# A change to a kernel

A Trainium2 kernel in raw Bass. Each change is traced through the code before it is run; then its result is given, and at the end why.

## The inputs

From the reference program:

~~~python
D_MODEL = 1024
BATCH = 1
SEQ = 256
DEPTH = 1
DEC_BATCH = 8
DEC_SEQ = 4
PAST_LEN = 2048
PAGE_SIZE = 128
D_MIX = D_MODEL
GLA_WIDTH = D_MIX // 2
GLA_HEADS = 4
GLA_DV = GLA_WIDTH // GLA_HEADS
GLA_KDIM = GLA_WIDTH // 2
GLA_DK = GLA_KDIM // GLA_HEADS
GLA_LOWRANK = 16
GLA_NORMALIZER = 16.0
HGRN_WIDTH = D_MIX - GLA_WIDTH
HGRN_EXPAND = 128
HGRN_HEADS = HGRN_WIDTH // HGRN_EXPAND
HGRN_DK = HGRN_EXPAND
HGRN_FDIM = HGRN_HEADS * HGRN_DK
HGRN_DV = HGRN_WIDTH // HGRN_HEADS
D_IN = 2 * GLA_KDIM + 2 * GLA_WIDTH + GLA_LOWRANK + 2 * HGRN_FDIM + 2 * HGRN_WIDTH
CHUNK = 64
N_EXPERTS = 32
TOP_K = 4
D_FF = D_MODEL
SWIGLU_LIMIT = 7.0
SWIGLU_ALPHA = 1.702
MOE_BLOCK = 128
PLE_DIM = 256
EPS = 1e-6
kernel_name = 'hymba_gla_hgrn2_moe_ple_step'
_drawn_inputs = setup_inputs
def setup_inputs(seed: int = 0) -> dict:
    key = jax.random.key(seed)
    ks = jax.random.split(key, 25)
    f32 = jnp.float32
    def nrm(k, shape, scale):
        return jax.random.normal(k, shape, f32) * scale
    return {
        'x_prompt': nrm(ks[0], (BATCH, SEQ, D_MODEL), 1.0),
        'x_sample': nrm(ks[1], (DEC_BATCH, DEC_SEQ, D_MODEL), 1.0),
        'p_prompt': nrm(ks[2], (DEPTH, BATCH, SEQ, PLE_DIM), 1.0),
        'p_sample': nrm(ks[3], (DEPTH, DEC_BATCH, DEC_SEQ, PLE_DIM), 1.0),
        'state_gla': nrm(ks[4], (DEPTH, DEC_BATCH, GLA_HEADS, GLA_DK, GLA_DV), 0.5),
        'state_hgrn': nrm(ks[5], (DEPTH, DEC_BATCH, HGRN_HEADS, HGRN_DK, HGRN_DV), 0.5),
        'g_mix': 1.0 + nrm(ks[6], (DEPTH, D_MODEL), 0.1),
        'w_in': nrm(ks[7], (DEPTH, D_MODEL, D_IN), D_MODEL ** -0.5),
        'w_gk2': nrm(ks[8], (DEPTH, GLA_LOWRANK, GLA_KDIM), GLA_LOWRANK ** -0.5),
        'b_gk2': nrm(ks[9], (DEPTH, GLA_KDIM), 0.1),
        'gn_gla': 1.0 + nrm(ks[10], (DEPTH, GLA_DV), 0.1),
        'lb_logits': nrm(ks[11], (DEPTH + 1, HGRN_FDIM), 0.1),
        'gn_hgrn': 1.0 + nrm(ks[12], (DEPTH, HGRN_DV), 0.1),
        'w_out': nrm(ks[13], (DEPTH, D_MIX, D_MODEL), D_MIX ** -0.5),
        'g_ffn': 1.0 + nrm(ks[14], (DEPTH, D_MODEL), 0.1),
        'w_router': nrm(ks[15], (DEPTH, D_MODEL, N_EXPERTS), D_MODEL ** -0.5),
        'b_router': nrm(ks[16], (DEPTH, N_EXPERTS), 0.01),
        'w_gu': nrm(ks[17], (DEPTH, N_EXPERTS, D_MODEL, 2 * D_FF), D_MODEL ** -0.5),
        'b_gu': nrm(ks[18], (DEPTH, N_EXPERTS, 2 * D_FF), 0.02),
        'w_dn': nrm(ks[19], (DEPTH, N_EXPERTS, D_FF, D_MODEL), D_FF ** -0.5),
        'b_dn': nrm(ks[20], (DEPTH, N_EXPERTS, D_MODEL), 0.02),
        'g_ple': 1.0 + nrm(ks[21], (DEPTH, D_MODEL), 0.1),
        'w_ple_gate': nrm(ks[22], (DEPTH, D_MODEL, D_MODEL), D_MODEL ** -0.5),
        'w_ple_proj': nrm(ks[23], (DEPTH, PLE_DIM, D_MODEL), PLE_DIM ** -0.5),
        'g_final': 1.0 + nrm(ks[24], (D_MODEL,), 0.1),
    }
def setup_inputs(seed=0):
    import zlib
    import numpy as np
    out = dict(_drawn_inputs(seed))
    spreads = {}
    factors = {'b_gu': 6.013, 'b_dn': 6.925, 'g_ple': 3.56}
    for name, (base, spread) in spreads.items():
        noise = np.random.default_rng([zlib.crc32(name.encode()), seed]).standard_normal(out[name].shape)
        drawn = base * np.exp(spread * noise) if base else spread * noise
        out[name] = __import__('jax').numpy.asarray(drawn.astype(out[name].dtype))
    for name, factor in factors.items():
        out[name] = (out[name] * factor).astype(out[name].dtype)
    return out
~~~

## The kernel

This version passes the check below. Parts that the changes do not touch are left out, as marked.

~~~python
from contextlib import ExitStack
import concourse.bass as bass
from concourse import mybir
F32 = mybir.dt.float32
I32 = mybir.dt.int32
U32 = mybir.dt.uint32
ALU = mybir.AluOpType
ACT = mybir.ActivationFunctionType
AX_X = mybir.AxisListType.X
P = 128
BANK = 512
EPS = 1e-6
SLOTS = 64
# ... lines 14 to 20 left out
    def add(self, ins):
        self.n += 1
        ins.then_inc(self.sem, 1)
    def wait(self):
        self.eng.wait_ge(self.sem, self.base + self.n)
def build(nc, io, out):
    D = io["x_prompt"].shape[2]
    L = io["x_prompt"].shape[1]
    SB, SL = io["x_sample"].shape[:2]
    S = SB * SL
    T = L + S
    E = io["w_router"].shape[2]
    FF = io["w_dn"].shape[2]
    PLE = io["w_ple_proj"].shape[1]
    GH, GK, GV = io["state_gla"].shape[2:]
    HH, HK, HV = io["state_hgrn"].shape[2:]
    RANK = io["w_gk2"].shape[1]
    KD = D // P
    KF = FF // P
    TT = L // P
    NT = TT + 1
    NCH = L // CHUNK
    PAIRS = GH * GK // P
    HEADS = GH + HH
    KU = PAIRS + HH
    TOPK = 4
    BLOCKS = -(-T // SLOTS)
    assert GV == HV == HK == P and GK * 2 == P and L == TT * P and S == 32 and BANK >= T
    assert TT == 2 and HEADS == KD == SB == 8
    tiles = [(t * P, P) for t in range(TT)] + [(L, S)]
    G = 4
# ... lines 52 to 60 left out
    NG = len(group_cols)
    Z_Q1, Z_K1, Z_Q2, Z_F2, Z_V, Z_I2, Z_G1, Z_G2 = 0, 2, 4, 8, 12, 16, 20, 24
    NZ = NG * G
    WSLOTS = 4
# ... lines 65 to 67 left out
    with ExitStack() as ctx:
# ... lines 69 to 112 left out
        wst = sb("wst", [P, WSLOTS, KD, P])
        blk = wst[:].rearrange("p a b c -> p (a b c)")
        bc = KD * SLOTS
        gbuf, ubuf, sbuf, hidT, xrow, yrow = (blk[:, i * bc:(i + 1) * bc] for i in range(6))
        y2 = [blk[:, (4 + 2 * i) * bc:(6 + 2 * i) * bc] for i in range(2)]
        assert 8 * bc <= WSLOTS * KD * P and KF == KD and bc == BANK == D // 2 == FF // 2
        tok = sb("tok", [P, NT, D])
        hT = sb("hT", [P, KD, T])
        aT = sb("aT", [P, KD, T])
        acc = sb("acc", [P, KD, T])
        s0 = sb("s0", [P, 2, SB, P])
        QUAD = 4
        assert E % QUAD == 0 and KD * QUAD * SLOTS <= min(KD * T, 2 * SB * P)
        xsT = [v[:, 0:KD * QUAD * SLOTS].rearrange("p (c x s) -> p c x s", c=KD, x=QUAD)
               for v in (aT[:].rearrange("p c t -> p (c t)"), s0[:].rearrange("p i b v -> p (i b v)"))]
        xsel = aT[:].rearrange("p c t -> p (c t)")[:, 0:bc]
        selT1 = aT[:].rearrange("p c t -> p (c t)")[:, bc:bc + T]
# ... lines 130 to 132 left out
        smp_tmp = acc[:, GH:KD, :].rearrange("p c t -> p (c t)")[:, 0:SB * P].rearrange("p (b v) -> p b v", b=SB)
        smp = sb("smp", [P, 2, P])
        smask = sb("smask", [P, SB])
        squares = tok[:].rearrange("p t d -> p (t d)")[:, 0:KD * T].rearrange("p (c t) -> p c t", t=T)
        pgt = blk[:, 0:2 * T].rearrange("p (i t) -> p i t", t=T)
        fin = blk[:, 2 * T:(2 + KD) * T].rearrange("p (c t) -> p c t", t=T)
        vmask = sb("vmask", [P, 2, SB, P])
        v_smp = tok[:, TT, 0:2 * P].rearrange("p (i v) -> p i v", i=2)
# ... lines 141 to 151 stand in the diff
        iota_i = ring[:, 0:BLOCKS * SLOTS].bitcast(I32)
        iota1 = sb("iota1", [P, BLOCKS * SLOTS])
        eps = sb("eps", [P, 1])
        NV = 4 * KD + PAIRS + 2 * HH + 2
        vec_rows = sb("vec_rows", [NV, P])
# ... lines 157 to 166 left out
        b_rt = sb("b_rt", [P, E])
        bgu = sb("bgu", [P, 2 * FF])
        b_dn = bgu[E:2 * E, 0:D]
        gateT = bgu[E:2 * E, D:D + T]
        ehot = sb("ehot", [P, SLOTS])
        pT = sb("pT", [P, PLE // P, T])
        w_pp = sb("w_pp", [P, PLE // P, D])
        logit = sb("logit", [P, NT, E])
# ... lines 175 to 177 left out
        pk = sb("pk", [P, NT, TOPK])
# ... lines 179 to 181 left out
        onehot, gated = (selg[:].rearrange("p t x s -> p (t x s)")[:, i * NT * TOPK * E:(i + 1) * NT * TOPK * E]
                         .rearrange("p (t k e) -> p t k e", t=NT, k=TOPK) for i in range(2))
        gate_e = sb("gate_e", [P, NT, E])
        memb = sb("memb", [P, NT, E])
        rankp = sb("rankp", [P, NT, E])
        cnt_f = sb("cnt_f", [1, E + 1])
        cnt_i = sb("cnt_i", [1, E + 1], I32)
        sel = sb("sel", [P, NT, QUAD, SLOTS])
        selT = sb("selT", [P, T])
        ps = ctx.enter_context(nc.psum_tensor("ps", [P, 8, BANK], F32))
# ... lines 192 to 205 left out
        bgu_loaded = sem("bgu_loaded")
        bdn_loaded = sem("bdn_loaded")
        gateT_done = sem("gateT_done")
        gateT_copied = sem("gateT_copied")
        sq_ready = sem("sq_ready")
        ss_ready = sem("ss_ready")
        act_link = sem("act_link")
        rinv_ready = sem("rinv_ready")
# ... lines 214 to 219 left out
        w_loaded = [sem(f"w_loaded{i}") for i in range(WSLOTS)]
# ... lines 221 to 246 left out
        o_ready = sem("o_ready")
# ... lines 248 to 260 left out
        h_ready = sem("h_ready")
        lgs_ready = sem("lgs_ready")
        rc_done = sem("rc_done")
        rc_copied = sem("rc_copied")
# ... lines 265 to 271 left out
        xn_done = sem("xn_done")
        xn_copied = sem("xn_copied")
        lg_done = sem("lg_done")
        pk_ready = sem("pk_ready")
        gate_done = sem("gate_done")
        pk_exp = sem("pk_exp")
        memb_ready = sem("memb_ready")
        rank_done = sem("rank_done")
        cnt_ready = sem("cnt_ready")
        u_loaded = [sem(f"u_loaded{i}") for i in range(UNITS + 2)]
        u_used = sem("u_used")
        sel_ready = sem("sel_ready")
        selg_ready = sem("selg_ready")
        ehot_ready = sem("ehot_ready")
        tok_zeroed = sem("tok_zeroed")
        rows_zeroed = sem("rows_zeroed")
# ... lines 288 to 324 left out
        block = ctx.enter_context(nc.Block())
        LOOP_G = 5
        LATE = LOOP_G * G
        SQ_LAST = 1 + KD + KD // 2
        SUM_BANK = (7, 0, 7)
# ... lines 330 to 335 stand in the diff
        PAIRS_E = E // 2
        CB_ALL = (PAIRS_E - 1) * (KD // 2)
        U_ALL = E * UNITS
        def unit_src(e, c):
# ... lines 340 to 345 left out
        slots.append(acc[:].rearrange("p c t -> p (c t)")[:, 0:UCOLS])
        V_SLOT, A_SLOT = UNITS, UNITS + 1
        PP0 = E - KD
        slot_of, before, turn = [], [], []
# ... lines 350 to 358 left out
        last_use = {i: u for u, i in enumerate(slot_of)}
# ... lines 360 to 370 left out
        def most_rows(eng):
            eng.wait_ge(cnt_ready, 1)
            return eng.value_load(cnt_i[0:1, E:E + 1], min_val=0, max_val=T)
        def overflow_blocks(eng, most, body, after=None):
# ... lines 375 to 386 left out
        def _(sp):
            cols = [(io["w_in"], c0 + j * P) for c0 in group_cols for j in range(G)]
            cols += [(io["w_out"], j * P) for j in range(KD)]
            def load_cols(i):
                w, c0 = cols[i]
                if i >= WSLOTS:
# ... lines 393 to 395 left out
                    else:
                        sp.wait_ge(h_done, last - NZ + 1)
                sp.dma_start(wst[:, i % WSLOTS], w[0, :, c0:c0 + P].rearrange("(c p) n -> p c n", p=P)) \
                    .then_inc(w_loaded[i % WSLOTS], 16)
# ... lines 400 to 405 left out
            for i in range(LATE + G):
                load_cols(i)
                if i == G:
                    sp.wait_ge(bgu_loaded, 16)
                    sp.dma_start(b_dn, io["b_dn"][0]).then_inc(bdn_loaded, 16)
# ... lines 411 to 413 left out
            sp.wait_ge(att_done, HEADS)
# ... lines 415 to 434 left out
            sp.wait_ge(o_ready, HEADS)
# ... lines 436 to 471 left out
        def _(pool):
# ... lines 473 to 504 left out
            for j in range(4):
                pool.dma_start(smask[j * S:(j + 1) * S, :], seqmask[:]).then_inc(smask_loaded, 16)
            pool.tensor_copy(maski[:], maskf).then_inc(consts_ready, 1)
            pool.wait_ge(consts_ready, 6)
            for j in range(1, 4):
                pool.dma_start(maski[j * S:(j + 1) * S, P:P + S], maski[0:S, P:P + S]).then_inc(smask_loaded, 16)
            pool.tensor_copy(iota1[:], iota_i).then_inc(consts_ready, 1)
# ... lines 512 to 515 left out
            pool.memset(rankp[:], 0.0).then_inc(rows_zeroed, 1)
            pool.wait_ge(rows_zeroed, 1)
# ... lines 518 to 522 left out
            for i in range(2):
                pool.tensor_tensor(vmask[:, i], v_smp[:, i].unsqueeze(1).to_broadcast([P, SB, P]),
                                   smask[:].unsqueeze(2).to_broadcast([P, SB, P]), ALU.mult).then_inc(vm_ready, 1)
            pool.wait_ge(ss_ready, 2)
            pool.memset(tok[32:64, TT, :], 0.0).then_inc(tok_zeroed, 1)
            pool.wait_ge(tok_zeroed, 1)
            pool.memset(tok[64:P, TT, :], 0.0).then_inc(tok_zeroed, 1)
        @block.scalar
        def _(act):
            lk = Links(act, act_link)
            act.dma_start(tok[:, 0:TT, :], io["x_prompt"][0].rearrange("(t p) d -> p t d", p=P)).then_inc(x_loaded, 16)
            act.dma_start(tok[0:S, TT, :], io["x_sample"].rearrange("b l d -> (b l) d")).then_inc(x_loaded, 16)
# ... lines 535 to 544 left out
            act.dma_start(b_rt[:], io["b_router"][0:1, :].to_broadcast([P, E])).then_inc(small_loaded, 16)
            act.dma_start(p_tok[:, 0:TT, :], io["p_prompt"][0, 0].rearrange("(t p) d -> p t d", p=P)).then_inc(ple_loaded, 16)
            act.dma_start(p_tok[0:S, TT, :], io["p_sample"][0].rearrange("b l d -> (b l) d")).then_inc(ple_loaded, 16)
            act.dma_start(w_pp[:], io["w_ple_proj"][0].rearrange("(c p) n -> p c n", p=P)).then_inc(ple_loaded, 16)
            for c in range(0, KD, 2):
                act.wait_ge(xT_done, c + 1)
                act.copy(hT[:, c, :], ps[:, c, 0:T]).then_inc(xT_copied_a, 1)
            def inv_rms(k):
# ... lines 553 to 557 left out
                act.activation(rinv[to], lnbuf[to], ACT.Exp, scale=-0.5).then_inc(rinv_ready, 1)
            act.wait_ge(xT_copied_v, KD // 2)
            act.wait_ge(xT_copied_a, KD // 2)
            act.activation(squares, hT[:], ACT.Square).then_inc(sq_ready, 1)
# ... lines 562 to 564 left out
            act.activation(lbt[:, 1:3], lbt[:, 1:3], ACT.Exp).then_inc(lb_exp, 1)
            act.wait_ge(r1_done, 1)
            act.copy(r1T[:], ps[0:RANK, 7, 0:T]).then_inc(r1_copied, 1)
# ... lines 568 to 570 left out
            act.activation(gs[:, 2], gs[:, 2], ACT.Ln, bias=ones[:, 0:1], scale=1.0).then_inc(gs_exp, 1)
            def copy_groups(g0, g1):
                with act.Fori(g0, g1) as g:
                    for j in range(G):
                        act.wait_ge(z_done, g * G + (j + 1))
                        act.copy(z[:, bass.ds(g * G + j, 1), :], ps[:, j:j + 1, 0:T]).then_inc(z_copied, 1)
# ... lines 577 to 584 left out
            act.activation(e_b, cum, ACT.Exp).then_inc(e_ready, 1)
            act.wait_ge(d1_ready, 1)
            act.activation(e_q, lam, ACT.Exp).then_inc(e_ready, 1)
            act.activation(e_k, lam, ACT.Exp, scale=-1.0).then_inc(e_ready, 1)
            copy_groups(3, 4)
            act.wait_ge(d3_ready, 1)
            act.activation(e_end, lam, ACT.Exp).then_inc(e_ready, 1)
            copy_groups(4, 5)
            act.wait_ge(z_copied, LATE)
            act.activation(acc[:, 0:G, :], z[:, Z_I2:Z_I2 + G, :], ACT.Sigmoid).then_inc(sig_ready, 1)
            def copy_late(i, bank):
                act.wait_ge(z_done, LATE + i + 1)
                act.copy(z[:, LATE + i, :], ps[:, bank, 0:T]).then_inc(z_copied, 1)
# ... lines 598 to 601 left out
            act.activation(acc[:, 0:G, :], z[:, Z_G1:Z_G1 + G, :], ACT.Sigmoid).then_inc(sig_ready, 1)
            def heads_rinv(i):
                act.wait_ge(oss_ready, 4 * (i + 1))
                a = osq[:, 4 * i:4 * (i + 1), :]
                lk.add(act.activation(a, ps[:, O_SUMS[i]:O_SUMS[i] + 4, 0:T], ACT.Ln, bias=eps[:, 0:1], scale=1.0 / P))
                lk.wait()
                act.activation(a, a, ACT.Exp, scale=-0.5).then_inc(orinv_ready, 1)
            def copy_heads(*heads):
                for h in heads:
                    act.wait_ge(o_done, h + 1)
                    act.copy(o_raw[:, h, :], ps[:, O_BANK[h], 0:T]).then_inc(o_copied, 1)
# ... lines 613 to 618 left out
            act.wait_ge(z_copied, NZ)
            act.activation(z[:, Z_G2:Z_G2 + G, :], z[:, Z_G2:Z_G2 + G, :], ACT.Sigmoid).then_inc(sig_ready, 1)
            copy_heads(2, 3, 4, 5)
            heads_rinv(0)
            copy_heads(6, 7)
            heads_rinv(HEADS // 4 - 1)
            for c in range(KD):
                act.wait_ge(h_ready, c + 1)
# ... lines 627 to 643 stand in the diff
                act.copy(xsT[g % 2][:, 2 * j:2 * j + 2].rearrange("p c x s -> p (c x s)"), ps[:, bank, :]).then_inc(xs_copied, 1)
            def copy_rows(e):
                act.wait_ge(u_used, (e + 1) * UNITS)
                to = y2[e // 2 % 2][(e % 2) * SLOTS:(e % 2 + 1) * SLOTS]
                for half in range(2 if e < E - 1 else 1):
                    act.copy(to[:, half * BANK:(half + 1) * BANK], ps[half * SLOTS:(half + 1) * SLOTS, 5, :]).then_inc(yr_copied, 1)
            for j in range(QUAD):
                copy_gathered(0, j)
            for e in range(E):
                if e:
# ... lines 654 to 659 stand in the diff
                    copy_gathered(e // QUAD + 1, e % QUAD)
                if e % 2 == 1:
                    act.wait_ge(st_done, e // 2 + 1)
                    act.copy(selT[:], ps[:, 3, 0:T]).then_inc(st_copied, 1)
                if e >= PP0:
                    act.wait_ge(pp_done, e - PP0 + 1)
                    act.copy(acc[:, e - PP0, :], ps[:, 4, 0:T]).then_inc(pp_copied, 1)
            copy_rows(E - 1)
            most = most_rows(act)
            def extra_block(n, e, j):
                act.wait_ge(ov_xs_done, n + 1)
                act.copy(xrow, ps[:, 2, :]).then_inc(ov_xs_copied, 1)
                act.wait_ge(ov_xT_done, n + 1)
                act.copy(xsel, ps[:, 3, :]).then_inc(ov_xT_copied, 1)
# ... lines 674 to 676 left out
                act.copy(hidT, ps[:, 4, :]).then_inc(ov_hT_copied, 1)
                act.wait_ge(ov_st_done, n + 1)
                act.copy(selT1, ps[:, 4, 0:T]).then_inc(ov_st_copied, 1)
                act.wait_ge(ov_y_done, n + 1)
                act.copy(yrow, ps[:, 5, :]).then_inc(ov_y_copied, 1)
                act.wait_ge(ov_added, n * KD + KD)
            overflow_blocks(act, most, extra_block)
            for c in range(KD // 2):
                act.wait_ge(rows_added, CB_ALL + c + 1)
                act.activation(squares[:, 2 * c:2 * c + 2, :], hT[:, 2 * c:2 * c + 2, :], ACT.Square).then_inc(sq_ready, 1)
            inv_rms(2)
            act.preload_act_table_set("sigmoid_and_others")
            for c in range(KD):
                act.wait_ge(pg_scaled, c + 1)
                act.activation(pgt[:, c % 2], pgt[:, c % 2], ACT.Sigmoid).then_inc(pg_sig, 1)
                if c:
                    act.wait_ge(h3_ready, c)
                    act.activation(squares[:, c - 1, :], hT[:, c - 1, :], ACT.Square).then_inc(sq_ready, 1)
            act.wait_ge(h3_ready, KD)
            act.activation(squares[:, KD - 1, :], hT[:, KD - 1, :], ACT.Square).then_inc(sq_ready, 1)
# ... lines 697 to 701 left out
            act.activation(rcol[:, 0:TT], rcol[:, 0:TT], ACT.Exp, scale=-0.5).then_inc(rinv_ready, 1)
            act.activation(rcol[0:S, TT:NT], rcol[0:S, TT:NT], ACT.Exp, scale=-0.5).then_inc(rinv_ready, 1)
            act.wait_ge(rinv_ready, 5)
            act.wait_ge(rc_done, 2)
# ... lines 706 to 708 left out
            act.activation(tok[0:S, TT, 0:BANK], ps[0:S, 4, :], ACT.Copy, scale=rcol[0:S, TT:NT]).then_inc(out_copied[TT], 1)
# ... lines 710 to 714 left out
        def _(pe):
            def mm(o, lhsT, rhs, start, stop):
                return pe.matmul(o, lhsT, rhs, start=start, stop=stop, skip_group_check=True)
# ... lines 718 to 727 left out
            pe.transpose(ps[:, 1, 0:NV], vec_rows[:], ident[0:NV, 0:NV]).then_inc(vec_done, 1)
# ... lines 729 to 736 left out
            for j in range(G):
# ... lines 738 to 744 left out
                if j == G - 2:
                    pe.wait_ge(r1w_loaded, 32)
                    pe.wait_ge(norm_ready, KD)
                    pe.wait_ge(rinv_ready, 1)
# ... lines 749 to 797 left out
            for h in range(HEADS):
# ... lines 799 to 806 left out
                mm(ps[r, b, L:T], e_k[:, u, L:T], q[:, L:T], True, True).then_inc(att_done, 1)
            pe.wait_ge(z_copied, LATE + 2)
            k = 0
            for u in range(KU):
                if u == 3:
                    pe.wait_ge(att_masked, HEADS)
# ... lines 813 to 837 left out
            def head_out(h):
# ... lines 839 to 845 left out
                mm(ps[:, b, L:T], smp[:, h // 4, :], ident[:, (h % 4) * S:(h % 4 + 1) * S], False, True).then_inc(o_done, 1)
# ... lines 847 to 852 left out
            def head_sums(i):
                for h in range(4 * i, 4 * i + 4):
                    pe.wait_ge(osq_ready, h + 1)
                    pe.wait_ge(o_copied, h + 1)
                    mm(ps[:, O_SUMS[i] + h % 4, 0:T], ones[:], osq[:, h, :], True, True).then_inc(oss_ready, 1)
            pe.wait_ge(s_ready, 1)
            pe.wait_ge(vm_ready, 2)
            for half in range(2):
                for h in range(GH):
                    r, k = slice(h * S, (h + 1) * S), slice((h % 2) * GK, (h % 2 + 1) * GK)
                    ins = mm(ps[k, 4 + 2 * (h // 2) + half, :], kend_smp[r, 0, k],
# ... lines 864 to 883 left out
                pe.wait_ge(z_copied, LATE + h + 3)
                head_out(h)
            pe.wait_ge(su_used, PAIRS + 2 * HH)
            head_sums(0)
# ... lines 888 to 893 stand in the diff
                ins = mm(ps[E:2 * E, SUM_BANK[1], 0:T], ones[:, 0:E], squares[:, c, :], c == 0, c == KD - 1)
                if c == KD - 1:
                    ins.then_inc(ss_ready, 1)
# ... lines 897 to 968 stand in the diff
                    ins.then_inc(xg_done, 1)
# ... lines 970 to 975 stand in the diff
                pe.wait_ge(yr_copied, 4 * p + 4)
                pe.wait_ge(st_copied, p + 1)
                if 4 * p + 2 * half:
                    pe.wait_ge(rows_added, 4 * p + 2 * half)
                if half:
                    pe.wait_ge(yr_copied, 4 * p + 6)
                for i in (2, 3, 0, 1):
# ... lines 983 to 992 stand in the diff
                    pe.wait_ge(xs_copied, e + c // 2 + 1)
                for b in range(2):
                    w, w0 = weights(e, c), b * FF
# ... lines 996 to 1011 stand in the diff
                    gather_chunk(g + 1, 2 * j)
                pe.wait_ge(hid_ready, e + 1)
                if e >= 2 and e % 2 == 0:
                    pe.wait_ge(st_copied, e // 2)
                for c in range(KF // 2):
                    ins = pe.transpose(ps[:, 3, c * P:(c + 1) * P], ubuf[:, c * P:(c + 1) * P], ident[:])
                ins.then_inc(hT_done, 1)
                if g + 1 < E // QUAD:
                    gather_chunk(g + 1, 2 * j + 1)
# ... lines 1021 to 1025 left out
                for c in range(KF // 2):
                    wait_weights(pe, e, KD + c)
                    for k in range(2):
                        kc = 2 * c + k
                        x0 = (kc % (KF // 2)) * P + (kc // (KF // 2)) * SLOTS
                        w, w0 = weights(e, KD + c), k * D
                        ins = halves(5, hidT[:, x0:x0 + SLOTS], w[:, w0:w0 + BANK], w[:, w0 + BANK:w0 + D],
                                     kc == 0, kc == KF - 1)
                    ins.then_inc(u_used, 1)
                    if c == 1 and e % 2 == 1:
                        pe.wait_ge(selg_ready, g + 1)
                        for t, (t0, m) in enumerate(tiles):
                            ins = pe.transpose(ps[:, 3, t0:t0 + m], selg[0:m, t, j - 1:j + 1, :].rearrange("p a s -> p (a s)"),
# ... lines 1039 to 1050 left out
            def extra_block(n, e, j):
# ... lines 1052 to 1093 left out
                for c in range(KD):
# ... lines 1095 to 1098 left out
                    mm(ps[:, 6, 0:T], yrow[r, x0:x0 + P], selT1[r, :], True, True).then_inc(ov_cb_done, 1)
# ... lines 1100 to 1120 left out
            for c in range(KD):
# ... lines 1122 to 1130 left out
                if c == 1:
                    pe.wait_ge(sq_summed, 1)
                    mm(ps[:, SUM_BANK[2], 0:T], ones[:], squares[:, 0, :], True, True).then_inc(ss_ready, 1)
# ... lines 1134 to 1148 left out
        def _(dve):
# ... lines 1150 to 1237 left out
            for t, (t0, n) in enumerate(tiles):
# ... lines 1239 to 1247 left out
                if t == 0:
# ... lines 1249 to 1251 left out
                    dve.tensor_tensor(i2, i2, acc[:, 0:G, :], ALU.mult).then_inc(v_ready, 1)
            for t in range(TT):
                dve.wait_ge(vt_done, t + 1)
                dve.tensor_copy(tok[:, t, :], ps[:, 2 * t:2 * t + 2, :].rearrange("p b n -> p (b n)")).then_inc(v_copied, 1)
# ... lines 1256 to 1259 left out
            for h in range(HEADS):
# ... lines 1261 to 1264 left out
                dve.copy_predicated(att[r, h, L:T], maski[r, P:P + S], ps[r, h % 4, L:T]).then_inc(att_masked, 1)
            k = 0
            for u in range(KU):
                parts = [(slice(0, GK), 0), (slice(GK, P), P)] if u < PAIRS else [(slice(0, P), 0)]
                for n0 in range(0, NCH, 2):
# ... lines 1270 to 1281 left out
                    dve.nop().then_inc(s_copied_u, 1)
                    k += 1
            dve.nop().then_inc(s_ready, 1)
            for i in range(2):
# ... lines 1286 to 1290 left out
                dve.tensor_reduce(smp[:, i, :], smp_tmp.rearrange("p b v -> p v b"), AX_X, ALU.add).then_inc(smp_ready, 1)
# ... lines 1292 to 1295 left out
            def head_norm(h):
                dve.wait_ge(orinv_ready, h // 4 + 1)
                gn = vecT[:, V_GN + (h >= GH):V_GN + (h >= GH) + 1]
                lk.add(dve.scalar_tensor_tensor(o_raw[:, h, :], o_raw[:, h, :], gn, osq[:, h, :], ALU.mult, ALU.mult))
                lk.wait()
                dve.tensor_tensor(acc[:, h, :], o_raw[:, h, :], z[:, Z_G1 + h, :], ALU.mult).then_inc(o_ready, 1)
# ... lines 1302 to 1310 left out
            for half in range(2):
# ... lines 1312 to 1315 left out
                if half == 0:
                    dve.wait_ge(sig_ready, 4)
                    g1 = z[:, Z_G1:Z_G1 + GH, :]
                    lk.add(dve.tensor_tensor(g1, g1, acc[:, 0:GH, :], ALU.mult))
                    lk.wait()
            for h in range(HEADS // 2):
                head_norm(h)
            dve.wait_ge(sig_ready, 5)
# ... lines 1324 to 1342 stand in the diff
            for t, (t0, n) in enumerate(tiles):
                lk.add(dve.max_index(idx8[0:n, t, :], top8[0:n, t, :], logit[0:n, t, :]))
            dve.tensor_tensor(pk[:], top8[:, :, 0:TOPK], top8[:, :, 0:1].to_broadcast([P, NT, TOPK]), ALU.subtract) \
                .then_inc(pk_ready, 1)
            lk.wait()
            lk.add(dve.tensor_scalar(idxf[:], idx8[:, :, 0:TOPK], 1.0, None, ALU.add))
            lk.wait()
            lk.add(dve.tensor_tensor(onehot.rearrange("p t k e -> p (t k) e"),
# ... lines 1351 to 1383 stand in the diff
                    dve.wait_ge(rows_added, k)
                dve.wait_ge(cb_done, k + 1)
                a = hT[:, 4 * half + 2:4 * half + 4, :]
                dve.tensor_tensor(a, a, ps[:, CB_BANK[2]:CB_BANK[2] + 2, 0:T], ALU.add).then_inc(rows_added, 1)
# ... lines 1388 to 1403 stand in the diff
                    if e + QUAD < E:
                        dve.wait_ge(selg_ready, g + 1)
                        dve.wait_ge(xg_done, QUAD * (g + 1))
                        select(g + 1)
# ... lines 1408 to 1412 left out
                dve.scalar_tensor_tensor(ubuf, ubuf, 1.0, gbuf, ALU.add, ALU.mult).then_inc(up_ready, 1)
                dve.wait_ge(up_ready, 2 * e + 2)
                dve.wait_ge(sigm_ready, e + 1)
                dve.tensor_tensor(ubuf, ubuf, sbuf, ALU.mult).then_inc(hid_ready, 1)
                if e + 1 < E:
                    hot(e + 1)
# ... lines 1419 to 1421 left out
            dve.tensor_copy(y2[(PAIRS_E - 1) % 2][SLOTS:P, BANK:D], ps[SLOTS:P, 5, :]).then_inc(last_copied, 1)
            most = most_rows(dve)
            def extra_block(n, e, j):
                dve.wait_ge(selg_ready, E // QUAD)
# ... lines 1426 to 1428 left out
                slot = iota1[:, bass.ds(j * SLOTS, SLOTS)]
                dve.tensor_tensor(sel[:, :, 0, :], slot.unsqueeze(1).to_broadcast([P, NT, SLOTS]),
                                  rankp[:, :, bass.ds(e, 1)].to_broadcast([P, NT, SLOTS]), ALU.is_equal).then_inc(ov_chain, 1)
                dve.wait_ge(ov_chain, n * 4 + 1)
                dve.tensor_copy(ehot[:], ident[:, bass.ds(e, 1)].to_broadcast([P, SLOTS])).then_inc(ov_sel, 1)
# ... lines 1434 to 1442 left out
                dve.scalar_tensor_tensor(ubuf, ubuf, 1.0, gbuf, ALU.add, ALU.mult).then_inc(ov_chain, 1)
                dve.wait_ge(ov_chain, n * 4 + 3)
                dve.wait_ge(ov_sig, n + 1)
                dve.tensor_tensor(ubuf, ubuf, sbuf, ALU.mult).then_inc(ov_hid, 1)
                for c in range(KD):
                    dve.wait_ge(ov_cb_done, n * KD + (c + 1))
                    dve.tensor_tensor(hT[:, c, :], hT[:, c, :], ps[:, 6, 0:T], ALU.add).then_inc(ov_added, 1)
                dve.wait_ge(ov_added, n * KD + KD)
                dve.wait_ge(ov_sel, n * 2 + 2)
                dve.nop().then_inc(ov_chain, 1)
# ... lines 1453 to 1471 left out
            def finish(c):
# ... lines 1473 to 1475 left out
                dve.tensor_tensor(hT[:, c, :], hT[:, c, :], pgt[:, c % 2], ALU.add).then_inc(h3_ready, 1)
# ... lines 1477 to 1484 left out
            dve.wait_ge(rinv_ready, 3)
            for c in range(KD):
                dve.wait_ge(pg_done, c + 1)
                dve.tensor_tensor(pgt[:, c % 2], ps[:, P_BANK[c], 0:T], rinv[:], ALU.mult).then_inc(pg_scaled, 1)
# ... lines 1489 to 1494 left out
            dve.wait_ge(rinv_ready, 5)
            dve.wait_ge(rc_done, 2)
# ... lines 1497 to 1499 left out
            dve.tensor_scalar(tok[0:S, TT, BANK:D], ps[0:S, 1, :], rcol[0:S, TT:NT], None, ALU.mult).then_inc(out_copied[TT], 1)
# ... lines 1501 to 1503 left out
def kernel(**inputs):
# ... lines 1505 to 1509 left out
    for name in _INS:
        a = np.ascontiguousarray(inputs[name])
        arrays[f"in_{name}"] = a
        io[name] = nc.dram_tensor(f"in_{name}", a.shape, mybir.dt.from_np(a.dtype), kind="ExternalInput").ap()
# ... lines 1514 to 1520 left out
~~~

## The check

Each version is built for the chip and then run in the instruction-level simulator with its race detector on. The run must end, and the outputs must be finite and agree with the reference within bounds. A version can fail by a data race, a semaphore race, a deadlock, NaN or inf, wrong values, a read of memory that it has not written, or a refusal by the build. The simulator fills memory that was never written with NaN and refuses most reads of bytes that still belong to an earlier tile.

## Change 1, to the kernel above

~~~diff
--- before.py
+++ after.py
@@ -141,11 +141,11 @@
         rcol = sb("rcol", [P, NT])
         rinv = sb("rinv", [P, T])
         lnbuf = sb("lnbuf", [P, T])
-        lgs = lnbuf[0:E, :]
         ident = sb("ident", [P, P])
         ones = sb("ones", [P, P])
         upper = sb("upper", [P, P])
         reset = sb("reset", [P, T])
+        lgs = reset[0:E, :]
         maskf = ring[:, BLOCKS * SLOTS:BLOCKS * SLOTS + P + 32]
         maski = sb("maski", [P, P + 32], I32)
         seqmask = sb("seqmask", [32, SB])
@@ -330,6 +330,8 @@
         P_BANK = (0, 1, 5, 0, 1, 0, 1, 0)
         O_BANK = (2, 3, 2, 3, 0, 1, 2, 3)
         O_SUMS = (4, 0)
+        XN_BANK = (2, 6, 4)
+        RANK_BANK = 3
         CB_BANK = (6, 7, 4, 5)
         LAST_BANK = (0, 6, 2, 4)
         XG_BANK = (2, 3, 6, 7)
@@ -627,17 +629,16 @@
                 act.activation(squares[:, c, :], hT[:, c, :], ACT.Square).then_inc(sq_ready, 1)
             inv_rms(1)
             act.wait_ge(rc_done, 1)
-            act.copy(rcol[:, 0:TT], ps[:, 1, 0:TT * P:P]).then_inc(rc_copied, 1)
-            act.copy(rcol[0:S, TT:NT], ps[0:S, 1, TT * P:TT * P + 1]).then_inc(rc_copied, 1)
+            act.copy(rcol[:, 0:TT], ps[:, 0, 0:TT * P:P]).then_inc(rc_copied, 1)
+            act.copy(rcol[0:S, TT:NT], ps[0:S, 0, TT * P:TT * P + 1]).then_inc(rc_copied, 1)
             act.wait_ge(rc_copied, 2)
             for t, (t0, n) in enumerate(tiles):
                 act.wait_ge(xn_done, t + 1)
-                act.activation(tok[0:n, t, :], ps[0:n, 2 + 2 * t:4 + 2 * t, :].rearrange("p b n -> p (b n)"), ACT.Copy,
+                act.activation(tok[0:n, t, :], ps[0:n, XN_BANK[t]:XN_BANK[t] + 2, :].rearrange("p b n -> p (b n)"), ACT.Copy,
                                scale=rcol[0:n, t:t + 1]).then_inc(xn_copied, 1)
-            act.wait_ge(pk_ready, 1)
-            act.activation(pk[:], pk[:], ACT.Exp).then_inc(pk_exp, 1)
-            act.wait_ge(gateT_done, 1)
-            act.copy(gateT, ps[0:E, 0, 0:T]).then_inc(gateT_copied, 1)
+                if t == 0:
+                    act.wait_ge(pk_ready, 1)
+                    act.activation(pk[:], pk[:], ACT.Exp).then_inc(pk_exp, 1)
             def copy_gathered(g, j):
                 act.wait_ge(xg_done, QUAD * g + j + 1)
                 bank = XG_BANK[j] if g == 0 else 2
@@ -654,6 +655,9 @@
                     copy_rows(e - 1)
                 act.wait_ge(gate_ready, e + 1)
                 act.activation(sbuf, gbuf, ACT.Sigmoid, scale=SWIGLU_ALPHA).then_inc(sigm_ready, 1)
+                if e == 0:
+                    act.wait_ge(gateT_done, 1)
+                    act.copy(gateT, ps[0:E, 4, 0:T]).then_inc(gateT_copied, 1)
                 act.wait_ge(hT_done, e + 1)
                 act.copy(hidT, ps[:, 3, :]).then_inc(hT_copied, 1)
                 if e + QUAD < E:
@@ -888,6 +892,9 @@
             for h in (6, 7):
                 head_out(h)
             head_sums(1)
+            def halves(bank, lhsT, rhs0, rhs1, start, stop):
+                mm(ps[0:SLOTS, bank, :], lhsT, rhs0, start, stop)
+                return mm(ps[SLOTS:P, bank, :], lhsT, rhs1, start, stop)
             def stream_chunk(c):
                 pe.wait_ge(sq_ready, 1 + c + 1)
                 pe.wait_ge(xg_ready, c + 1)
@@ -897,72 +904,85 @@
                 ins = mm(ps[0:E, 1, 0:T], w_rt[:, c, :], aT[:, c, :], c == 0, c == KD - 1)
                 if c == KD - 1:
                     ins.then_inc(lg_done, 1)
+            def out_bank(c):
+                return 4 + (c if c < 4 else c % 2)
             def project_out(c, h0, h1):
                 for h in range(h0, h1):
-                    ins = mm(ps[:, 4 + c % 4, 0:T], wst[:, (NZ + c) % WSLOTS, h, :], acc[:, h, :], h == 0, h == HEADS - 1)
+                    if c == 0:
+                        pe.wait_ge(o_ready, h + 1)
+                    ins = mm(ps[:, out_bank(c), 0:T], wst[:, (NZ + c) % WSLOTS, h, :], acc[:, h, :], h == 0, h == HEADS - 1)
                 return ins
-            pe.wait_ge(o_ready, HEADS // 2)
+            def rows_chunk(c, t):
+                t0, n = tiles[t]
+                return pe.transpose(ps[0:n, XN_BANK[t] + c // 4, (c % 4) * P:(c % 4 + 1) * P], aT[:, c, t0:t0 + n], ident[:])
             pe.wait_ge(orinv_ready, 1)
             for c in range(4):
                 pe.wait_ge(w_loaded[(NZ + c) % WSLOTS], 16 * (NG + 1))
                 project_out(c, 0, HEADS // 2)
-            pe.wait_ge(o_ready, HEADS)
             pe.wait_ge(orinv_ready, 2)
             for c in range(4):
                 project_out(c, HEADS // 2, HEADS).then_inc(h_done, 1)
             for c in range(4, KD):
                 pe.wait_ge(w_loaded[(NZ + c) % WSLOTS], 16 * (NG + 2))
-                pe.wait_ge(h_ready, c - 3)
+                pe.wait_ge(h_ready, c - 3 if c < 6 else c - 1)
                 project_out(c, 0, HEADS).then_inc(h_done, 1)
-                stream_chunk(c - 4)
-            for c in range(KD - 4, KD):
-                stream_chunk(c)
+                chunks = range(0 if c == 4 else c - 1, c)
+                for k in chunks:
+                    stream_chunk(k)
+                for k in chunks:
+                    for t in range(TT):
+                        rows_chunk(k, t)
+            stream_chunk(KD - 1)
+            for t in range(TT):
+                rows_chunk(KD - 1, t).then_inc(xn_done, 1)
             pe.wait_ge(h_ready, KD)
-            for t, (t0, n) in enumerate(tiles):
-                for c in range(KD):
-                    ins = pe.transpose(ps[0:n, 2 + 2 * t + c // 4, (c % 4) * P:(c % 4 + 1) * P], aT[:, c, t0:t0 + n], ident[:])
-                ins.then_inc(xn_done, 1)
+            for c in range(KD):
+                ins = rows_chunk(c, TT)
+            ins.then_inc(xn_done, 1)
             pe.wait_ge(lgs_ready, 1)
             for t, (t0, n) in enumerate(tiles):
-                ins = pe.transpose(ps[0:n, 0, t * E:(t + 1) * E], lgs[:, t0:t0 + n], ident[0:E, 0:E])
+                ins = pe.transpose(ps[0:n, 1, t * E:(t + 1) * E], lgs[:, t0:t0 + n], ident[0:E, 0:E])
             ins.then_inc(lg_done, 1)
-            def rinv_columns(bank):
-                for t, (t0, n) in enumerate(tiles):
-                    ins = pe.transpose(ps[0:n, bank, t * P:t * P + E], rinv[0:E, t0:t0 + n], ident[0:E, 0:E])
-                ins.then_inc(rc_done, 1)
-            rinv_columns(1)
+            pe.wait_ge(rinv_ready, 2)
+            for t, (t0, n) in enumerate(tiles):
+                ins = pe.transpose(ps[0:n, 0, t * P:t * P + E], rinv[0:E, t0:t0 + n], ident[0:E, 0:E])
+            ins.then_inc(rc_done, 1)
+            def bias(e):
+                pe.wait_ge(ehot_ready, e + 1)
+                for b in range(2):
+                    halves(b, ehot[:], bgu[:, b * FF:b * FF + BANK], bgu[:, b * FF + BANK:(b + 1) * FF], True, False)
+            pe.wait_ge(bdn_loaded, 16)
+            pe.wait_ge(bgu_loaded, 16)
+            pe.wait_ge(lgs_ready, 2)
+            pe.wait_ge(rc_copied, 2)
+            bias(0)
             pe.wait_ge(memb_ready, 1)
-            pe.wait_ge(rc_copied, 2)
+            pe.wait_ge(xn_copied, 1)
             for t, (t0, n) in enumerate(tiles):
                 for s in range(t + 1):
                     m = tiles[s][1]
                     lhs = upper[0:m, 0:n] if s == t else ones[0:m, 0:n]
-                    mm(ps[0:n, 1, t * E:(t + 1) * E], lhs, memb[0:m, s, :], s == 0, s == t)
+                    mm(ps[0:n, RANK_BANK, t * E:(t + 1) * E], lhs, memb[0:m, s, :], s == 0, s == t)
             for s, (_, m) in enumerate(tiles):
-                ins = mm(ps[0:1, 1, NT * E:(NT + 1) * E], ones[0:m, 0:1], memb[0:m, s, :], s == 0, s == NT - 1)
+                ins = mm(ps[0:1, RANK_BANK, NT * E:(NT + 1) * E], ones[0:m, 0:1], memb[0:m, s, :], s == 0, s == NT - 1)
             ins.then_inc(rank_done, 1)
-            pe.wait_ge(gate_done, 1)
-            for t, (t0, n) in enumerate(tiles):
-                ins = pe.transpose(ps[0:E, 0, t0:t0 + n], gate_e[0:n, t, :], ident[0:n, 0:n])
-            ins.then_inc(gateT_done, 1)
-            pe.wait_ge(gateT_copied, 1)
             pe.wait_ge(xn_copied, NT)
-            pe.wait_ge(bdn_loaded, 16)
-            pe.wait_ge(bgu_loaded, 16)
             pe.wait_ge(tok_zeroed, 2)
-            def halves(bank, lhsT, rhs0, rhs1, start, stop):
-                mm(ps[0:SLOTS, bank, :], lhsT, rhs0, start, stop)
-                return mm(ps[SLOTS:P, bank, :], lhsT, rhs1, start, stop)
+            pe.wait_ge(rows_zeroed, 1)
             def gather_chunk(g, c):
                 j = c // 2
                 if c % 2 == 0:
                     if g:
                         pe.wait_ge(xs_copied, QUAD * g + j)
-                    if j == 0:
-                        pe.wait_ge(sel_ready, g + 1)
+                    if j == 0 and g:
+                        pe.wait_ge(sel_ready, g + NT)
+                    if j == 1 and g == 0:
+                        pe.wait_ge(cnt_ready, 1)
                 bank = XG_BANK[j] if g == 0 else 2
                 w = QUAD * SLOTS
                 for t in range(NT):
+                    if g == 0 and c == 0:
+                        pe.wait_ge(sel_ready, t + 1)
                     ins = mm(ps[:, bank, (c % 2) * w:(c % 2 + 1) * w], tok[:, t, c * P:(c + 1) * P],
                              sel[:, t].rearrange("p x s -> p (x s)"), t == 0, t == NT - 1)
                 if c % 2 == 1:
@@ -970,6 +990,8 @@
             def combine(p, c, bank):
                 ins = mm(ps[:, bank, 0:T], y2[p % 2][:, c * P:(c + 1) * P], selT[:], True, p > 0)
                 if p == 0:
+                    if c == 2:
+                        pe.wait_ge(gateT_copied, 1)
                     ins = mm(ps[:, bank, 0:T], b_dn[:, c * P:(c + 1) * P], gateT, False, True)
                 return ins
             def combine_half(p, half):
@@ -983,10 +1005,6 @@
                     ins = combine(p, 4 * half + i, CB_BANK[i])
                     if i % 2:
                         ins.then_inc(cb_done, 1)
-            def bias(e):
-                pe.wait_ge(ehot_ready, e + 1)
-                for b in range(2):
-                    halves(b, ehot[:], bgu[:, b * FF:b * FF + BANK], bgu[:, b * FF + BANK:(b + 1) * FF], True, False)
             def gate_up(e, c):
                 wait_weights(pe, e, c)
                 if e % QUAD == 0 and c % 2 == 0:
@@ -996,16 +1014,22 @@
                     ins = halves(b, xsT[e // QUAD % 2][:, c, e % QUAD, :], w[:, w0:w0 + BANK], w[:, w0 + BANK:w0 + FF],
                                  False, c == KD - 1)
                 ins.then_inc(u_used, 1)
-            for c in range(4):
+            for c in range(2):
                 gather_chunk(0, c)
             for e in range(E):
                 g, j = e // QUAD, e % QUAD
-                bias(e)
+                if e:
+                    bias(e)
                 for c in range(KD):
                     gate_up(e, c)
-                    if e == 0 and c in (1, 3):
-                        gather_chunk(0, c + 3)
-                        gather_chunk(0, c + 4)
+                    if e == 0 and c in (0, 1, 3):
+                        for k in (2, 3) if c == 0 else (4, 5) if c == 1 else (6, 7):
+                            gather_chunk(0, k)
+                if e == 0:
+                    pe.wait_ge(gate_done, 1)
+                    for t, (t0, n) in enumerate(tiles):
+                        ins = pe.transpose(ps[0:E, 4, t0:t0 + n], gate_e[0:n, t, :], ident[0:n, 0:n])
+                    ins.then_inc(gateT_done, 1)
                 if e >= 2:
                     combine_half(e // 2 - 1, e % 2)
                 if g + 1 < E // QUAD:
@@ -1324,19 +1348,26 @@
             for h in range(HEADS // 2, HEADS):
                 head_norm(h)
             dve.wait_ge(o_ready, HEADS)
+            def hot(e):
+                dve.tensor_copy(ehot[:], ident[:, e:e + 1].to_broadcast([P, SLOTS])).then_inc(ehot_ready, 1)
+            hot(0)
+            dve.wait_ge(rows_zeroed, 1)
             for c in range(KD):
                 dve.wait_ge(h_done, c + 1)
-                dve.tensor_tensor(hT[:, c, :], hT[:, c, :], ps[:, 4 + c % 4, 0:T], ALU.add).then_inc(h_ready, 1)
+                dve.tensor_tensor(hT[:, c, :], hT[:, c, :], ps[:, 4 + (c if c < 4 else c % 2), 0:T], ALU.add).then_inc(h_ready, 1)
                 dve.wait_ge(h_ready, c + 1)
                 dve.tensor_scalar(aT[:, c, :], hT[:, c, :], vecT[:, V_FFN + c:V_FFN + c + 1], None, ALU.mult).then_inc(xg_ready, 1)
             dve.wait_ge(lg_done, 1)
-            dve.wait_ge(rinv_ready, 2)
-            dve.tensor_tensor(lgs, ps[0:E, 1, 0:T], rinv[0:E, :], ALU.mult).then_inc(lgs_ready, 1)
+            dve.tensor_copy(lgs, ps[0:E, 1, 0:T]).then_inc(lgs_ready, 1)
             dve.wait_ge(small_loaded, 16 * 2)
             dve.wait_ge(lg_done, 2)
+            dve.wait_ge(rc_copied, 2)
             for t, (t0, n) in enumerate(tiles):
-                lk.add(dve.tensor_tensor(logit[0:n, t, :], ps[0:n, 0, t * E:(t + 1) * E], b_rt[0:n, :], ALU.add))
-            lk.wait()
+                ins = dve.scalar_tensor_tensor(logit[0:n, t, :], ps[0:n, 1, t * E:(t + 1) * E], rcol[0:n, t:t + 1], b_rt[0:n, :],
+                                               ALU.mult, ALU.add)
+                lk.add(ins)
+            lk.wait()
+            dve.nop().then_inc(lgs_ready, 1)
             for t, (t0, n) in enumerate(tiles):
                 lk.add(dve.max(top8[0:n, t, :], logit[0:n, t, :]))
             lk.wait()
@@ -1351,33 +1382,37 @@
                                      iota1[:, 0:E].unsqueeze(1).to_broadcast([P, NT * TOPK, E]),
                                      idxf[:].rearrange("p t k -> p (t k)").unsqueeze(2).to_broadcast([P, NT * TOPK, E]), ALU.is_equal))
             lk.wait()
-            dve.tensor_reduce(memb[:], onehot.rearrange("p t k e -> p t e k"), AX_X, ALU.add).then_inc(memb_ready, 1)
+            lk.add(dve.tensor_tensor(gated[:, :, 0:2, :], onehot[:, :, 0:2, :], onehot[:, :, 2:4, :], ALU.add))
+            lk.wait()
+            dve.tensor_tensor(memb[:], gated[:, :, 0, :], gated[:, :, 1, :], ALU.add).then_inc(memb_ready, 1)
             dve.wait_ge(pk_exp, 1)
             lk.add(dve.tensor_reduce(psum_k[:, :, 0:1], pk[:], AX_X, ALU.add))
             lk.wait()
             lk.add(dve.reciprocal(psum_k[:, :, 1:2], psum_k[:, :, 0:1]))
             lk.wait()
             lk.add(dve.tensor_tensor(pk[:], pk[:], psum_k[:, :, 1:2].to_broadcast([P, NT, TOPK]), ALU.mult))
-            lk.wait()
+            dve.wait_ge(rank_done, 1)
+            for t, (t0, n) in enumerate(tiles):
+                lk.add(dve.scalar_tensor_tensor(rankp[0:n, t, :], ps[0:n, RANK_BANK, t * E:(t + 1) * E], 1.0, memb[0:n, t, :],
+                                                ALU.add, ALU.mult))
+            lk.wait()
+            for t in range(NT):
+                dve.tensor_tensor(sel[:, t], iota1[:, 0:SLOTS].unsqueeze(1).to_broadcast([P, QUAD, SLOTS]),
+                                  rankp[:, t, 0:QUAD].unsqueeze(2).to_broadcast([P, QUAD, SLOTS]),
+                                  ALU.is_equal).then_inc(sel_ready, 1)
+            lk.add(dve.tensor_copy(cnt_f[:, 0:E], ps[0:1, RANK_BANK, NT * E:(NT + 1) * E]))
+            lk.wait()
+            lk.add(dve.tensor_reduce(cnt_f[:, E:E + 1], cnt_f[:, 0:E], AX_X, ALU.max))
+            lk.wait()
+            dve.tensor_copy(cnt_i[:], cnt_f[:]).then_inc(cnt_ready, 1)
             lk.add(dve.tensor_tensor(gated.rearrange("p t k e -> p (t k) e"), onehot.rearrange("p t k e -> p (t k) e"),
                                      pk[:].rearrange("p t k -> p (t k)").unsqueeze(2).to_broadcast([P, NT * TOPK, E]), ALU.mult))
             lk.wait()
             dve.tensor_reduce(gate_e[:], gated.rearrange("p t k e -> p t e k"), AX_X, ALU.add).then_inc(gate_done, 1)
-            dve.wait_ge(rank_done, 1)
-            for t, (t0, n) in enumerate(tiles):
-                lk.add(dve.scalar_tensor_tensor(rankp[0:n, t, :], ps[0:n, 1, t * E:(t + 1) * E], 1.0, memb[0:n, t, :],
-                                                ALU.add, ALU.mult))
-            lk.add(dve.tensor_copy(cnt_f[:, 0:E], ps[0:1, 1, NT * E:(NT + 1) * E]))
-            lk.wait()
-            lk.add(dve.tensor_reduce(cnt_f[:, E:E + 1], cnt_f[:, 0:E], AX_X, ALU.max))
-            lk.wait()
-            dve.tensor_copy(cnt_i[:], cnt_f[:]).then_inc(cnt_ready, 1)
             def select(g):
                 dve.tensor_tensor(sel[:], iota1[:, 0:SLOTS].unsqueeze(1).unsqueeze(1).to_broadcast([P, NT, QUAD, SLOTS]),
                                   rankp[:, :, g * QUAD:(g + 1) * QUAD].unsqueeze(3).to_broadcast([P, NT, QUAD, SLOTS]),
                                   ALU.is_equal).then_inc(sel_ready, 1)
-            def hot(e):
-                dve.tensor_copy(ehot[:], ident[:, e:e + 1].to_broadcast([P, SLOTS])).then_inc(ehot_ready, 1)
             def add_half(p, half):
                 k = 4 * p + 2 * half
                 if k:
@@ -1388,16 +1423,12 @@
                 dve.wait_ge(cb_done, k + 2)
                 a = hT[:, 4 * half:4 * half + 2, :]
                 dve.tensor_tensor(a, a, ps[:, CB_BANK[0]:CB_BANK[0] + 2, 0:T], ALU.add).then_inc(rows_added, 1)
-            lk.wait()
-            dve.wait_ge(rows_zeroed, 1)
-            select(0)
-            hot(0)
             for e in range(E):
                 if e % QUAD == 0:
                     g = e // QUAD
                     if g:
                         dve.wait_ge(st_done, 2 * g)
-                    dve.wait_ge(sel_ready, g + 1)
+                    dve.wait_ge(sel_ready, g + NT)
                     dve.wait_ge(gate_done, 1)
                     dve.tensor_tensor(selg[:], sel[:], gate_e[:, :, e:e + QUAD].unsqueeze(3).to_broadcast([P, NT, QUAD, SLOTS]),
                                       ALU.mult).then_inc(selg_ready, 1)
~~~

### Trace

1. Hunks in order.
 - `lgs` moves from `lnbuf[0:E]` to `reset[0:E]`.
 - `XN_BANK=(2,6,4)` and `RANK_BANK=3` are added.
 - ACT: rcol copies read bank 0; xn copies use XN_BANK; the pk Exp moves inside t==0; the gateT copy (bank 4) moves to e==0.
 - PE: `halves` and `bias` are defined earlier; output banks become 4..7 then 4,5; row transposes are interleaved; bias(0) precedes the rank matmuls; rank goes to bank 3; the gather order changes; gate_e transposes go to bank 4 after gate_up(0).
 - PE: combine waits `gateT_copied`.
 - DVE: hot(0) and the `rows_zeroed` wait move up; logits are scaled by rcol; memb comes from two adds; rankp, sel and cnt precede gate_e; sel_ready counts become g+NT.

2. `lgs` in `reset`. The DVE copy into lgs no longer waits for `rinv_ready` 2, so with lnbuf it could meet ACT's inv_rms(1). The move removes that overlap. PE reads lgs after `lgs_ready` 1, which the copy itself raises. Readers of `reset` stand in left-out lines; no printed line reads it after this point.

3. Output projection. c=0..3 go to banks 4,5,6,7 and c=4..7 to 4,5,4,5. Before c=4 the wait is h_ready 1 (bank 4 read), before c=5 it is 2 (bank 5), before c=6 it is 5 (c=4 read), before c=7 it is 6. DVE adds from the same index formula. PE waits o_ready h+1 only for c==0, but that c leads both half loops, so c=1..3 follow complete waits. o_ready comes from DVE head_norm, which needs orinv_ready and sig_ready, not h_done. No cycle.

4. Row transposes. Can tile 1 (banks 6,7) overwrite c=2 or c=3 before DVE reads them? At c==4, chunks are 0..3, and all four stream_chunk calls precede any rows_chunk; stream_chunk(3) waits xg_ready 4, which DVE raises after h_ready 4. Banks 6,7 are read by then. Chunks 4, 5, 6 follow at c=5, 6, 7, and chunk 7 follows stream_chunk(7). Tile 0 uses banks 2,3, whose head sums ACT read before orinv_ready 2. Tile 2 uses 4,5 after h_ready 8. Each xn_done sits on the tile's last transpose, and the Trainium skill's tensor-engine page states that matmuls start and end in program order.

5. `squares` aliases tok. ACT writes tok[...,0] after xn_done 1, and stream_chunk(7), the last reader, stands before that transpose on PE. Pool's zeroing still waits ss_ready 2. Covered.

6. Logits. lgs transposes overwrite bank 1 after lgs_ready 1, hence after DVE's read. rinv transposes write bank 0 after rinv_ready 2, hence after ACT read the sums there. ACT takes columns 0, 128 and 256, matching `t * P`. DVE waits rc_copied 2, then computes psum·rcol + b_rt: one PSUM tensor, one SBUF tensor and a [n,1] scalar, which is legal. Algebra is unchanged: scaling by rinv per token, then bias. The nop's lgs_ready 2 follows lk.wait(), so it is a true completion.

7. Cycle test over ACT. ACT copies tile 0, then waits pk_ready. DVE reaches pk_ready from lg_done 2 and rc_copied 2, neither behind xn_copied. PE's rank needs memb_ready and xn_copied 1, given before the pk wait. ACT then finishes tiles 1 and 2. No cycle.

8. bias(0) reads `bgu[:, ...]` over 128 partitions, including `gateT = bgu[E:2E, D:D+T]`, now before gateT is written. Does it read unwritten bytes (0·NaN)? ehot rows 32..127 are zero, so values need only be finite. The fill of bgu is left out. What prints: SP waits `bgu_loaded` 16 before loading b_dn into rows 32..63, which disjoint rows of b_gu would not need unless an earlier fill covered rows 32..63. Rows 64..127 and columns past D+T also had to be filled in the passing code. Printed lines point to a fill of the whole buffer, without proving it.

9. gateT's later write. The transposes follow bias(0) on PE, so ACT's copy after gateT_done is behind bias(0)'s reads. Does bias(1) meet that write? PE's next matmuls need hidT, which ACT copies after gateT on the same queue; the Trainium skill calls ScalarE strict FIFO. The hT_copied wait on PE lies in left-out lines 1021 to 1025. combine waits gateT_copied at c==2, the first c of order (2,3,0,1), before any read as operand.

10. Banks 0,1 for bias(0): read by ACT (rc_copied 2) and DVE (lgs_ready 2), both waited. The open group stays until gate_up(0): rank uses bank 3, gathers bank 2, then 3, 6, 7. No start flag touches 0 or 1.

11. Rank in bank 3. It waits xn_copied 1, so tile 0's rows are read. Columns run 0..95 plus 96..127. Gather chunk 2 writes bank 3 after cnt_ready 1, which follows the rankp and cnt_f reads with lk.wait(). Gather chunk 0 uses bank 2 after xn_copied 3. Bank 4 for gate_e is free after xn_copied 3 and is next used by combine, behind gateT_copied.

12. Counts. sel_ready reaches 3 for g=0, 4 after select(1), and 10 after select(7); waits are g+3, so 3, 4, 10. Gather(0,0) waits 1, 2, 3 by tile. The schedule is gate_up c=0, gather 2,3; c=1, gather 4,5; c=3, gather 6,7. The waits at c=0,2,4,6 want xs_copied 1,2,3,4, each from an already issued pair. ehot_ready 1 is raised early, and e=0 skips a second bias.

13. memb. gated slots 0..1 receive onehot 0..1 plus 2..3, lk.wait(), then their sum: four terms. The later overwrite of gated follows rank_done, itself after memb_ready. pk's multiply is covered by the lk.wait() after rankp. rankp's zero fill is waited on before the loop. gate_done is raised before selg, which overwrites onehot and gated and waits gate_done.

14. `rinv_columns` is deleted; its printed call goes too. The final section forms rcol directly with `scale=-0.5`, so it has no visible need of rinv columns, though its waits for `rc_done` 2 rest on a raiser in left-out lines.

15. Weighing. No failure follows from the printed lines. The riskiest new access is bias(0) over the gateT bytes, closed only indirectly by the bgu_loaded ordering before b_dn; next is bias(1) after the gateT copy, closed by ACT's order and the hidT copy. The forecast is a pass.

Verdict before the run: it passes the check (chance of passing: 80 in 100).

### Result

The version passed the check.

## Why change 1 passed

A near version failed with a data race:

~~~text
RaceCondition: Single-core race (core 0)
WRITE(lnbuf) without proper synchronization with prior op WRITE(lnbuf) which is Activation instruction #91, but this WRITE is only synchronized with Activation instructions through #90.
Prior Instruction I-1305 : ACT Activation wait:S[ss_ready]>=2 out=[dt.float32@lnbuf_set:[[288, 32], [1, 288]]] in=[dt.float32@ps_set+131072:[[4096, 32], [1, 288]], dt.float32@eps_set+32:[[1, 32], [1, 1]], 0.0009765625, 0] func=ActivationFunctionType.Ln  update:S[act_link]++1
Current Instruction I-6069 : DVE TensorCopy wait:S[lg_done]>=1 out=[dt.float32@lnbuf_set:[[288, 32], [1, 288]]] in=[dt.float32@ps_set+512:[[4096, 32], [1, 288]]]  update:S[lgs_ready]++1
~~~

From that version to this one:

~~~diff
--- before.py
+++ after.py
@@ -142,9 +142,9 @@
         rinv = sb("rinv", [P, T])
         lnbuf = sb("lnbuf", [P, T])
-        lgs = lnbuf[0:E, :]
         ident = sb("ident", [P, P])
         ones = sb("ones", [P, P])
         upper = sb("upper", [P, P])
         reset = sb("reset", [P, T])
+        lgs = reset[0:E, :]
         maskf = ring[:, BLOCKS * SLOTS:BLOCKS * SLOTS + P + 32]
         maski = sb("maski", [P, P + 32], I32)
~~~

The place that could most easily break is `dve.tensor_copy(lgs, ps[0:E, 1, 0:T])`. The change drops `dve.wait_ge(rinv_ready, 2)` from in front of it, leaving only `dve.wait_ge(lg_done, 1)`. That wait had also ordered DVE behind ACT's use of `lnbuf`: inside `inv_rms` the Exp that reads `lnbuf[to]` raises `rinv_ready`, and it follows the Ln that writes `lnbuf`.

The near version kept `lgs = lnbuf[0:E, :]`. Its message names the pair: the ACT Activation I-1305 (Ln, waiting `ss_ready` >= 2, out lnbuf) and the DVE TensorCopy I-6069 (waiting `lg_done` >= 1, out lnbuf, raising `lgs_ready`). The ACT write is number 91; DVE is synchronized only through number 90.

`lg_done` comes from a PE matmul on the router weights, which says nothing of ACT's Ln. `lgs = reset[0:E, :]` gives the copy other bytes, so ACT's Ln need not precede it. The rest of the removed order is restored where needed: PE waits `rinv_ready` 2 before transposing `rinv`, and DVE waits `rc_copied` 2 before using `rcol`.

The rule, from the message: two engines' writes to the same bytes need a semaphore chain between them.

On a chip. No chip run of this version is shown, and a pass in the simulator leaves that open.

The trace in hindsight. The forecast was right. Step 2 decided it: it saw that the copy no longer waits for `rinv_ready` 2 and that lnbuf would meet `inv_rms(1)`, which is the near version's pair.

Step 12's counts hold: three increments for group 0 plus one for each of groups 1 to 7 give 10, and `e + c // 2 + 1` gives 1, 2, 3, 4 at c=0, 2, 4, 6.

Step 11 is false where it puts combine's use of bank 4 "behind gateT_copied". The first combine has c=2 and `CB_BANK[2]`, which is bank 4, and its `y2` matmul writes that bank before `pe.wait_ge(gateT_copied, 1)`. What orders that write behind ACT's copy out of bank 4 is `pe.wait_ge(yr_copied, 4 * p + 4)`, because ACT raises `yr_copied` only after the gateT copy in its own queue.

Step 9 is loose in "PE's next matmuls need hidT": a gather for group 1 and the `ubuf` transposes come first, and it is the down projection, still before bias(1), that reads `hidT`.

Steps 2, 8, 9 and 14 rested on left-out lines: the readers of `reset`, the fill of `bgu`, PE's wait for hidT, and calls of `rinv_columns`. The pass settles these for the checker only.

To carry over. When a change removes a wait before a write, list every buffer that the wait also protected, including aliases such as `lgs` inside `lnbuf`, and find for each either another wait (or, between accesses of one engine, an explicit drain) or separate bytes, which for two engines in PSUM means a separate bank or quadrant.
